# A change to a kernel

A Trainium2 kernel in Tile. Each change is traced through the code before it is run; then its result is given, and at the end why.

## The inputs

From the reference program:

~~~python
D_MODEL = 1024
BATCH = 1
SEQ = 512
DEPTH = 1
GRID_W = 64
CTX_LEN = 256
CHUNK = 64
HG_HEADS = 8
HG_DK = 128
HG_DV = 128
HG_WIDTH = HG_HEADS * HG_DK
MA_INNER = 2 * D_MODEL
MA_HEAD_DIM = 64
MA_HEADS = MA_INNER // MA_HEAD_DIM
MA_GROUPS = 8
MA_STATE = 128
MA_CONV = 5
MA_XB = MA_INNER + MA_GROUPS * MA_STATE
MA_XBC = MA_XB + MA_GROUPS * MA_STATE
PEER_HEADS = 8
PEER_NKEYS = 128
PEER_EXPERTS = PEER_NKEYS * PEER_NKEYS
PEER_TOPK = 16
PEER_DKEY = 256
PEER_BLOCK = 128
DN_ALPHA = (2.0 * DEPTH) ** 0.25
DN_BETA = (8.0 * DEPTH) ** -0.25
LN_EPS = 1e-6
STATE_SIZES = (HG_WIDTH, HG_WIDTH, HG_WIDTH, MA_XB, MA_HEADS, MA_HEADS)
READ_SIZES = (HG_WIDTH, HG_WIDTH, MA_GROUPS * MA_STATE, MA_INNER, D_MODEL, D_MODEL)
STATE_DIM = sum(STATE_SIZES)
IN_DIM = STATE_DIM + sum(READ_SIZES)
kernel_name = 'hybrid_hgrn2_ssd_peer_dit_block'
_first_inputs = setup_inputs
_narrow_inputs = setup_inputs
~~~

The reference program's inputs, by name, type and shape:

~~~text
x: float32 [1, 512, 1024]
c: float32 [1, 1024]
ctx: float32 [1, 256, 1024]
c_ctx: float32 [1024]
w_ada: float32 [1, 1024, 6144]
b_ada: float32 [1, 6144]
w_in: float32 [1, 1024, 13376]
hg_lb_logits: float32 [2, 2, 1024]
hg_norm_w: float32 [1, 128]
ma_conv_w: float32 [1, 4096, 5]
ma_conv_b: float32 [1, 4096]
ma_dt_bias: float32 [1, 2, 32]
ma_a_log: float32 [1, 2, 32]
ma_d: float32 [1, 32]
ma_norm_w: float32 [1, 2048]
w_branch_a: float32 [1, 1024, 1024]
w_branch_b: float32 [1, 2048, 1024]
w_out: float32 [1, 1024, 1024]
ln1_g: float32 [1, 1024]
ln1_b: float32 [1, 1024]
peer_wq: float32 [1, 1024, 2048]
peer_subkeys: float32 [1, 8, 2, 128, 128]
peer_u: float32 [1, 16384, 1024]
peer_v: float32 [1, 16384, 1024]
ln2_g: float32 [1, 1024]
ln2_b: float32 [1, 1024]
~~~

## The kernel

This version passes the check below. Parts that the changes do not touch are left out, as marked.

~~~python
import itertools
import math
from contextlib import ExitStack
import numpy as np
import concourse.bass as bass
import concourse.tile as tile
from concourse import mybir
F32 = mybir.dt.float32
F32R = mybir.dt.float32r
BF = mybir.dt.bfloat16
U8 = mybir.dt.uint8
I32 = mybir.dt.int32
# ... lines 13 to 18 left out
P = 128
D = 1024
KD = 8
T = 512
TT = 4
TC = 256
TA = T + TC
HEADS = 8
GROUPS = 8
EPS = 1e-6
ALPHA = 2.0 ** 0.25
EARLY = 9
NB = 1
HPLAN = ("b", "s", "s", "ss", "s", "ss", "s", "ss")
# ... lines 33 to 39 stand in the diff
    cols = []
    for h in range(HEADS):
        cols += [O_FF + h * P, O_FB + h * P, O_IV + h * P, O_Q + h * P, O_OG + h * P]
    for g in range(GROUPS):
# ... lines 44 to 47 left out
def constants():
    i = np.arange(P)
    a = i[:, None]
    b = i[None, :]
    f = np.float32
    cst = [np.eye(P), a <= b, a >= b, a > b, a < b, np.ones((P, P)), np.broadcast_to(i.astype(f)[None, :], (P, P))]
    return np.ascontiguousarray(np.concatenate([np.asarray(x).astype(f) for x in cst], 1))
C_ID, C_LE, C_GE, C_GT, C_LT, C_ONE, C_IOTA = range(7)
class K:
# ... lines 57 to 59 left out
    def pool(self, name, bufs=1, space=None):
# ... lines 61 to 65 left out
    def setup(self):
        nc, a = self.nc, self.a
        self.cp = self.pool("consts")
        self.st = nc.gpsimd
        self.wp = self.pool("weights")
        self.dram = self.pool("dram", space=DRAM)
        self.pp_cm = self.tc.tile_pool(name="psum", bufs=1, space=PSUM)
        self.pp = self.pp_cm.__enter__()
        cst = self.cp.tile([P, 7, P], F32, name="cst")
# ... lines 75 to 78 left out
        self.ones_r = self.cp.tile([P, P], F32R, name="ones_r")
        nc.vector.tensor_copy(self.ones_r, self.ones)
        self.eps = self.cp.tile([P, 1], F32, name="eps")
# ... lines 82 to 84 left out
    def split(self, hi, lo, src):
        nc = self.nc
        return (nc.scalar.activation(hi, src, AF.Copy),
                nc.vector.tensor_tensor(lo, src, hi.bitcast(F32), op=ALU.subtract))
    def weights(self, src):
        return self.weights_split(*self.weights_load(src))
    def weights_load(self, src):
        w = self.wp.tile([P, KD, P], F32, name="w_raw", bufs=3)
        return w, self.nc.sync.dma_start(w, src)
    def weights_split(self, w, ld):
        wh = self.wp.tile([P, KD, P], F32R, name="w_hi", bufs=2)
        wl = self.wp.tile([P, KD, P], F32R, name="w_lo", bufs=2)
        self.w_ins = (ld,) + self.split(wh, wl, w)
        return wh, wl
    def mm3(self, ps, wts, xh, xl, sl, first=True, last=True, ks=range(KD)):
        nc = self.nc
        wh, wl = wts
        for k in ks:
            h, l = (xh[k][:, sl], xl[k][:, sl]) if isinstance(xh, list) else (xh[:, k, sl], xl[:, k, sl])
            nc.tensor.matmul(ps, lhsT=wh[:, k], rhs=h, start=first and k == ks[0], stop=False)
            nc.tensor.matmul(ps, lhsT=wh[:, k], rhs=l, start=False, stop=False)
            nc.tensor.matmul(ps, lhsT=wl[:, k], rhs=h, start=False, stop=last and k == ks[-1])
    def ada_setup(self):
        nc, a, cp = self.nc, self.a, self.cp
        cc = cp.tile([P, 2, KD], F32, name="cc")
        nc.sync.dma_start(cc, a["cc"])
        nc.scalar.activation(cc, cc, AF.Silu)
        self.cl = cp.tile([P, KD, 32], F32, name="cl")
        for i in range(2):
            nc.vector.tensor_copy(self.cl[:, :, 16 * i:16 * i + 16], cc[:, i].unsqueeze(2).to_broadcast([P, KD, 16]))
        self.bada = cp.tile([P, 48], F32, name="bada")
# ... lines 116 to 120 left out
    def ada_cols(self, blk, row):
        nc = self.nc
        tp = self.ps().rearrange("p (a b c d) -> p a b c d", a=4, b=4, c=2)
        for q in range(4):
            nc.tensor.transpose(tp[:, q].rearrange("p a b c -> p (a b c)"), row[:, q * P:(q + 1) * P], self.ident)
        md = self.cp.tile([P, 2, 4, 4], F32, name=f"mod{blk}")
# ... lines 127 to 130 left out
    def ada_rest(self):
        nc, a = self.nc, self.a
        for blk in (1, 2):
# ... lines 134 to 136 left out
                    w = self.wp.tile([P, D], F32, name="w_raw", bufs=3)
# ... lines 138 to 140 left out
            row = self.cp.tile([P, 512], F32, name=f"ada_row{blk}")
# ... lines 142 to 159 left out
    def ps(self, tag="wk", bufs=6):
        return self.pp.tile([P, 512], F32, name=tag, bufs=bufs)
# ... lines 162 to 167 left out
        for sl in (slice(0, T), slice(T, TA))[:2 if with_ctx else 1]:
            pt = self.ps("mm", 2)[:, :sl.stop - sl.start]
            self.mm3(pt, wts, self.uh, self.ul, sl)
            yield pt
    def tmp(self):
        return self.tpool.tile([P, T], F32, name="tmp", bufs=7)
    def silu_ps(self, dst, ps, n=T):
# ... lines 175 to 177 left out
        nc.scalar.activation(h, ps, AF.Copy, scale=0.5)
        nc.scalar.activation(t, ps, AF.Tanh, scale=0.5)
# ... lines 180 to 192 left out
        nc.scalar.activation(r, ps, AF.Ln, bias=self.eps, scale=1.0 / n)
        nc.scalar.activation(r, r, AF.Exp, scale=-0.5)
        return r
    def hgrn(self):
        nc, a = self.nc, self.a
        with self.tc.tile_pool(name="o", bufs=1, side="right", reuse_waits="tile") as op:
# ... lines 199 to 210 left out
                pa = self.ps("mm", 2)
# ... lines 212 to 215 left out
    def hgrn_heads(self):
        nc, a = self.nc, self.a
        with self.tc.tile_pool(name="hg", bufs=1, reuse_waits="tile") as hp:
# ... lines 219 to 231 left out
            nc.scalar.activation(e, e, AF.Exp)
# ... lines 233 to 239 left out
            cur, before = {}, iter(())
            for _ in self.hgrn_inputs(hp, 0, fm, fa, cur):
                pass
            for h in range(HEADS):
                nxt = {}
                scan = self.hgrn_scan(hp, h, mask, hw, cur)
                if h + 1 < HEADS:
                    plan = zip(HPLAN, self.hgrn_inputs(hp, h + 1, fm, fa, nxt))
                else:
                    self.dt_proj()
                    plan = zip(HLAST, self.gate_b)
# ... lines 251 to 256 stand in the diff
    def hgrn_inputs(self, hp, h, fm, fa, res):
        nc = self.nc
        V, A = nc.vector, nc.scalar
        mul = ALU.mult
        F = hp.tile([P, 2, TA], F32, name="hg_F", bufs=2)
        Kk = hp.tile([P, 2, TA], F32, name="hg_K", bufs=2)
        for d in range(2):
            for n, p in enumerate(self.proj(5 * h + d, True)):
                A.activation(F[:, d, :TC] if n else F[:, d, TC:], p, AF.Tanh, scale=0.5)
                if n == 0:
                    yield
            V.tensor_scalar(F[:, d], F[:, d], fm[:, d, h:h + 1], fa[:, d, h:h + 1], op0=mul, op1=ALU.add)
            V.tensor_scalar(Kk[:, d], F[:, d], -1.0, 1.0, op0=mul, op1=ALU.add)
            yield
        vT = hp.tile([P, TA], F32, name="hg_vT")
        for n, p in enumerate(self.proj(5 * h + 2, True)):
            A.activation(vT[:, :TC] if n else vT[:, TC:], p, AF.Copy)
            if n == 0:
                yield
        v = hp.tile([P, 6, P], F32, name="hg_v", bufs=2)
        for i0, n in ((0, 2), (2, 4)):
# ... lines 278 to 280 left out
            A.activation(v[:, i0:i0 + n], tp[:, :n], AF.Copy)
        yield
# ... lines 283 to 289 left out
    def hgrn_scan(self, hp, h, mask, hw, inputs):
        nc = self.nc
        V, A = nc.vector, nc.scalar
        mul = ALU.mult
# ... lines 294 to 301 left out
        ps = self.ps().rearrange("p (a b) -> p a b", b=P)
# ... lines 303 to 308 left out
        cur, off = F, 0
        for lv in range(9):
# ... lines 311 to 356 left out
            cur, off = nxt, off + nb // 2
# ... lines 358 to 366 left out
        sp = self.ps().rearrange("p (a b) -> p a b", b=P)
# ... lines 368 to 379 left out
        yield
        pr = next(sums)
        r = self.rstd_ps(pr, P)
        o = self.tmp()
        V.tensor_tensor(o, po, r, op=mul)
        V.scalar_tensor_tensor(o, o, hw, sog, op0=mul, op1=mul)
        self.split(self.oh[h], self.ol[h], o)
    def dt_proj(self):
# ... lines 388 to 390 left out
        w = self.wp.tile([P, KD, 64], F32, name="w_raw", bufs=3)
        nc.sync.dma_start(w, a["w_dt"])
        wh = self.wp.tile([P, KD, 64], F32R, name="w_hi", bufs=2)
        wl = self.wp.tile([P, KD, 64], F32R, name="w_lo", bufs=2)
        self.split(wh, wl, w)
        pt, pc = self.ps("mm", 2)[:64], self.ps("mm", 2)[:64, :TC]
        self.mm3(pt, (wh, wl), self.uh, self.ul, slice(0, T))
        self.mm3(pc, (wh, wl), self.uh, self.ul, slice(T, TA))
# ... lines 399 to 401 left out
        nc.scalar.activation(x[:, :TC], pc, AF.Identity, bias=self.dt_col[:, 0:1])
    def dt_stage(self):
        nc, a = self.nc, self.a
        V, A = nc.vector, nc.scalar
        mul, add = ALU.mult, ALU.add
        sc = self.tpool.tile
        self.wgt = sc([P, 6, 64], F32, name="wgt")
        self.est = sc([P, 5, 2, 32], F32, name="est")
        self.b_scr = self.dram.tile([2, 64, T], F32R, name="b_scr")
        self.l_hl = [sc([64, T], F32R, name=f"l_hl{i}") for i in range(2)]
        with self.tc.tile_pool(name="dt", bufs=1, reuse_waits="tile") as dp:
            col, x = self.dt_col, self.dt_x
            ea = dp.tile([64, 1], F32, name="dt_a")
            A.activation(ea, col[:, 1:2], AF.Exp)
            def t_(nm, dt=F32):
                return dp.tile([64, TA], dt, name="dt_" + nm)
            e, s, y, dt, dA = t_("e"), t_("s"), t_("y"), t_("dt"), t_("dA")
            A.activation(e, x, AF.Abs)
            A.activation(e, e, AF.Exp, scale=-1.0)
# ... lines 421 to 436 left out
            V.copy_predicated(lnd, small, x)
            dtt = dp.tile([P, 6, 64], F32, name="dt_tok")
            dAt = [dp.tile([P, 6, 64], F32, name=f"dA_tok{d}") for d in range(2)]
            for src in (dt, dA):
# ... lines 441 to 443 left out
                if src is dt:
                    A.activation(dtt, tp, AF.Copy)
                else:
                    for d in range(2):
                        V.memset(dAt[d], 0.0)
                        A.activation(dAt[d].rearrange("p c (g d h) -> p (c g) d h", d=2, h=4)[:, :, d],
                                     tp.rearrange("p c (g d h) -> p (c g) d h", d=2, h=4)[:, :, d], AF.Copy)
# ... lines 451 to 455 left out
            A.activation(l.rearrange("p (c t) -> p c t", t=P), lp, AF.Copy)
            self.split(self.l_hl[0], self.l_hl[1], l)
            bias = s[:, :T]
            V.tensor_tensor(bias, lnd[:, TC:], l, op=ALU.subtract)
            b_hl = [dp.tile([64, T], F32R, name=f"b_hl{i}") for i in range(2)]
            self.split(b_hl[0], b_hl[1], bias)
            for i in range(2):
                self.dma_r(self.b_scr[i], b_hl[i])
            wp_ = self.ps()[:, :384].rearrange("p (c n) -> p c n", n=64)
            for c in range(6):
                for d in range(2):
                    nc.tensor.matmul(wp_[:, c], lhsT=self.cst[:, (C_GT, C_LT)[d]], rhs=dAt[d][:, c], start=d == 0, stop=d == 1)
            A.activation(self.wgt, wp_, AF.Exp)
            V.tensor_tensor(self.wgt, self.wgt, dtt, op=mul)
            tp = self.ps()[:, :384]
            for d in range(2):
                nc.tensor.matmul(tp, lhsT=self.ones, rhs=dAt[d].rearrange("p c n -> p (c n)"), start=d == 0, stop=d == 1)
            tp = tp.rearrange("p (c g d h) -> p c g d h", c=6, g=8, d=2)
            A.activation(self.est[:, :, 0].rearrange("p c (g h) -> p c g h", h=4), tp[:, :5, :, 0], AF.Exp)
            for st, c in enumerate((1, 0, 5, 4, 3)):
                A.activation(self.est[:, st, 1].rearrange("p (g h) -> p g h", h=4), tp[:, c, :, 1], AF.Exp)
            self.dump("dt", dt)
            self.dump("wgt", self.wgt)
    def ssd(self):
        nc, a = self.nc, self.a
        V = nc.vector
        with self.tc.tile_pool(name="ssd", bufs=1, reuse_waits="tile") as sp:
            cw = sp.tile([P, 32, 6], F32, name="cw")
            nc.sync.dma_start(cw, a["conv"])
            V.tensor_scalar(cw, cw, 0.5, None, op0=ALU.mult)
            nw = sp.tile([P, 2, 16], F32, name="ma_nw")
            nc.sync.dma_start(nw, a["ma_cols"])
            LH = [sp.tile([24, 8, P], F32R, name=f"LH{i}") for i in range(2)]
            RH = [sp.tile([24, T], F32R, name=f"RH{i}") for i in range(2)]
            ES = sp.tile([24, 4, P], F32R, name="ES")
            for q in range(4):
                st = self.tmp()[:24]
                nc.sync.dma_start(st, a["ssd_sel"][:, q * T:(q + 1) * T])
                if q < 2:
                    dst = [LH[i][:, 4 * q:4 * q + 4].rearrange("p a b -> p (a b)") for i in range(2)]
                else:
# ... lines 497 to 506 stand in the diff
                V.memset(pads[i], 0.0)
                V.memset(padc[i], 0.0)
            self.yz = self.dram.tile([16, P, T], F32, name="yz_scr")
            cnt = [0]
            def conv(idx, ch, dst, with_ctx):
# ... lines 512 to 514 left out
                for n, p in enumerate(self.proj(idx, with_ctx)):
                    tok = n == 0
                    if tok:
                        nc.scalar.activation(pd[:, :, 2:10].rearrange("p w r -> p r w"),
                                             p.rearrange("p (r w) -> p r w", r=8), AF.Copy)
                    else:
                        nc.scalar.activation(pcx[:, 2:2 + TC], p, AF.Copy)
# ... lines 522 to 525 left out
                    ac = part(self.tmp())
# ... lines 527 to 529 left out
                    th = part(self.tmp())
                    nc.scalar.activation(th, ac, AF.Tanh)
                    V.scalar_tensor_tensor(part(dst[:, -T:] if tok else dst), th, 1.0, ac, op0=ALU.add, op1=ALU.mult)
                    yield
            gates = itertools.chain(self.gates_a(), self.gate_b)
            cur, before = {}, iter(())
            for _ in self.ssd_inputs(sp, 0, conv, cur):
# ... lines 537 to 543 stand in the diff
                    plan = zip(LAST, gates)
# ... lines 545 to 550 stand in the diff
        self.yz_cm = self.tc.tile_pool(name="yz", bufs=1, side="right", reuse_waits="tile")
        yzp = self.yz_cm.__enter__()
        self.yzt = [[yzp.tile([P, KD, T], F32R, name=f"yz{i}{j}") for j in range(2)] for i in range(2)]
        def load_yz(k):
            w = self.wp.tile([P, 2, T], F32, name="w_raw", bufs=3)
            nc.sync.dma_start(w, self.yz[k:k + 2].rearrange("k p t -> p k t"))
            self.split(*(y[k // 8][:, k % 8:k % 8 + 2] for y in self.yzt), w)
        k = 0
        for _ in gates:
# ... lines 560 to 565 left out
    def gates_a(self):
        nc = self.nc
        for j in range(8):
            y = self.tmp()
            nc.sync.dma_start(y, self.ya[j])
            t = self.tmp()
            nc.scalar.activation(t, next(self.proj(88 + 2 * j, False)), AF.Tanh, scale=0.5)
            nc.vector.scalar_tensor_tensor(t, t, 1.0, y, op0=ALU.add, op1=ALU.mult)
            self.st.dma_start(self.gab[0, j], t)
            yield
    def gates_b(self):
        for j in range(8):
            t = self.tmp()
            self.nc.scalar.activation(t, next(self.proj(89 + 2 * j, False)), AF.Tanh, scale=0.5)
            self.st.dma_start(self.gab[1, j], t)
            yield
    def ssd_inputs(self, sp, g, conv, res):
        nc = self.nc
        V, A = nc.vector, nc.scalar
        mul, add = ALU.mult, ALU.add
        base = 40 + 6 * g
        xs = []
        for j in range(2):
            xs.append(sp.tile([P, TA], F32, name="xs", bufs=4))
            yield from conv(base + j, 2 * g + j, xs[j], True)
        B = sp.tile([P, TA], F32, name="Bc", bufs=2)
        yield from conv(base + 2, 16 + g, B, True)
        C = sp.tile([P, T], F32, name="Cc", bufs=2)
        z = []
        res.update(xs=xs, B=B, C=C, z=z)
        yield from conv(base + 3, 24 + g, C, False)
        for j in range(2):
            pz = next(self.proj(base + 4 + j, False))
            zz = sp.tile([P, T], F32, name="z", bufs=4)
            h, t = self.tmp(), self.tmp()
            pv = pz.rearrange("p (r w) -> p r w", r=8)
            A.activation(h.rearrange("p (w r) -> p r w", r=8), pv, AF.Copy, scale=0.5)
            A.activation(t.rearrange("p (w r) -> p r w", r=8), pv, AF.Tanh, scale=0.5)
# ... lines 604 to 610 stand in the diff
        xs, B, C, z = (inputs[k] for k in ("xs", "B", "C", "z"))
        for i in range(2):
            self.dma_r(RH[8 * i:8 * i + 8], self.l_hl[i][8 * g:8 * g + 8])
            self.dma_r(LH[16 + 4 * i:20 + 4 * i], self.b_scr[i, 8 * g:8 * g + 8].rearrange("p (c s) -> c p s", s=P))
        xt = sp.tile([P, 6, 256], F32, name="x_tok")
        for j in range(2):
            for i0, n in ((0, 2), (2, 4)):
# ... lines 618 to 620 left out
                A.activation(xt[:, i0:i0 + n, j * P:(j + 1) * P], tp[:, :n], AF.Copy)
        bt = sp.tile([P, 6, P], F32, name="B_tok")
        for i0, n in ((0, 2), (2, 4)):
# ... lines 624 to 626 left out
            A.activation(bt[:, i0:i0 + n], tp[:, :n], AF.Copy)
        yield
        xw = [sp.tile([P, 6, 256], F32, name=f"xw{d}") for d in range(2)]
        for d, c0, c1 in ((0, 0, 2), (1, 0, 2), (0, 2, 5), (1, 3, 6)):
            w = self.wgt[:, c0:c1, 8 * g + 4 * d:8 * g + 4 * d + 4].unsqueeze(3).to_broadcast([P, c1 - c0, 4, 64])
            V.tensor_tensor(xw[d][:, c0:c1].rearrange("p c (h n) -> p c h n", n=64),
                            xt[:, c0:c1].rearrange("p c (h n) -> p c h n", n=64), w, op=mul)
        hs = sp.tile([P, 5, 2, 256], F32, name="h_st")
        for st in range(5):
            ps = self.ps().rearrange("p (a b) -> p a b", b=256)
            for d, c in ((0, st), (1, (1, 0, 5, 4, 3)[st])):
                nc.tensor.matmul(ps[:, d], lhsT=bt[:, c], rhs=xw[d][:, c], start=True, stop=True)
            if st == 0:
                A.activation(hs[:, 0], ps, AF.Copy)
            else:
                w = self.est[:, st, :, 4 * g:4 * g + 4].unsqueeze(3).to_broadcast([P, 2, 4, 64])
                V.tensor_tensor(hs[:, st].rearrange("p d (h n) -> p d h n", n=64),
                                hs[:, st - 1].rearrange("p d (h n) -> p d h n", n=64), w, op=mul)
                V.tensor_tensor(hs[:, st], hs[:, st], ps, op=add)
        yield
        cbp = self.ps().rearrange("p (a b) -> p a b", b=P)
# ... lines 648 to 671 stand in the diff
        for j in range(2):
            if j:
                Ms = scores(j)
            yield
            yi = self.ps()
            for c in range(4):
                for hh in range(2):
# ... lines 679 to 684 stand in the diff
                nc.tensor.matmul(pe, lhsT=ES[:, 2 * d + j], rhs=RH, start=True, stop=True)
                E = self.tmp()
                A.activation(E, pe, AF.Exp)
                pi = self.ps()
                for c in range(4):
                    nc.tensor.matmul(pi[:, c * P:(c + 1) * P],
                                     lhsT=hs[:, 1 + (3 - c if d else c), d, j * P:(j + 1) * P],
# ... lines 692 to 697 stand in the diff
            V.scalar_tensor_tensor(y, xs[j][:, TC:], nw[:, 1, 2 * g + j:2 * g + j + 1], td[0], op0=mul, op1=add)
            if g == 0 and j == 0:
                self.dump("y0", y)
            V.tensor_tensor(z[j], y, z[j], op=mul)
            ys.append(z[j])
            yield
        sq = [self.tmp() for _ in ys]
# ... lines 705 to 708 left out
        yield
        r = self.rstd_ps(next(sums), 256)
        for j in range(2):
            i = 2 * g + j
            V.scalar_tensor_tensor(ys[j], ys[j], nw[:, 0, i:i + 1], r, op0=mul, op1=mul)
            self.st.dma_start(self.yz[i], ys[j])
            if "yz" in self.dbg:
                nc.sync.dma_start(self.dbg["yz"][i], ys[j])
    def merge(self):
        nc, a, tc = self.nc, self.a, self.tc
        V, A = nc.vector, nc.scalar
        mul, add, sub = ALU.mult, ALU.add, ALU.subtract
        self.tp_cm.__exit__(None, None, None)
        with ExitStack() as rs:
            gm = rs.enter_context(tc.tile_pool(name="gm", bufs=1, reuse_waits="tile"))
            g_t = gm.tile([P, D], F32, name="g_row")
            self.gate_row(2, g_t)
            self.g2 = self.dram.tile([P, D], F32, name="g2_scr")
# ... lines 727 to 735 left out
                    w = self.wp.tile([P, 4, 256], F32, name="w_raw", bufs=3)
# ... lines 737 to 740 left out
                pb = self.ps("mm", 2)
# ... lines 742 to 758 left out
            po = rs.enter_context(tc.tile_pool(name="post", bufs=1, side="right", reuse_waits="tile"))
            wo.append([po.tile([P, KD, 256], F32R, name=f"wo{i}") for i in range(2)])
            load_wo(3)
            row = {}
            for nm in ("ln1_g", "ln1_b"):
                row[nm] = po.tile([P, D], F32, name=nm)
                nc.sync.dma_start(row[nm], a[nm].to_broadcast([P, D]))
            self.x1 = self.dram.tile([TT, P, D], F32, name="x1_scr")
            xs, zs = [], []
            for i in range(TT):
                xs.append(po.tile([P, D], F32, name="x_in", bufs=4))
                nc.sync.dma_start(xs[i], a["x"][i * P:(i + 1) * P])
                A.activation(xs[i], xs[i], AF.Copy, scale=ALPHA)
            def out_proj(i, qs):
                for q in qs:
                    ps = self.ps("mm", 2)[:, :256]
# ... lines 775 to 778 left out
                    sl = slice(q * 256, (q + 1) * 256)
                    t = po.tile([P, 256], F32, name="g_mix", bufs=2)
                    V.tensor_tensor(t, ps, self.g1[:, sl], op=mul)
                    nc.gpsimd.tensor_tensor(xs[i][:, sl], xs[i][:, sl], t, op=add)
            self.acts = self.dram.tile([P, P, T], F32, name="act_scr")
            def tail(*tiles):
                z = [xs[i] for i in tiles]
                self.norm(po, [(x, x) for x in z], row["ln1_g"], row["ln1_b"])
                xn = [po.tile([P, D], F32, name="xn", bufs=2) for _ in z]
                self.norm(po, list(zip(z, xn)))
                for n, i in enumerate(tiles):
                    self.st.dma_start(self.x1[i], z[n])
                    if "x1" in self.dbg:
                        nc.sync.dma_start(self.dbg["x1"][i], z[n])
                    self.modulated_T(po, xn[n], self.uh, self.ul, self.sc2, self.sh2, slice(i * P, (i + 1) * P))
# ... lines 794 to 797 left out
            for i in (2, 3):
                out_proj(i, (0,))
            out_proj(2, (1, 2, 3))
            tail(0)
            out_proj(3, (1, 2, 3))
            tail(1)
            for e in range(EARLY):
                self.u_tile(e, slice(0, 256), gt()[:, :256])
            with tc.issue_after(self.n_ins[1].ins):
                tail(2, 3)
            self.dump("u2h", self.uh.bitcast(F32))
            self.dump("u2l", self.ul.bitcast(F32))
    def u_tile(self, e, sl, act):
        wts = self.weights(self.a["u"][e])
        ps = self.ps("mm", 2)[:, sl]
        self.mm3(ps, wts, self.uh, self.ul, sl)
        self.nc.scalar.activation(act, ps, AF.Gelu)
        self.st.dma_start(self.acts[e, :, sl], act)
    def route(self, pp, iT):
        nc, a = self.nc, self.a
        V, A = nc.vector, nc.scalar
        mul, add = ALU.mult, ALU.add
        sk = pp.tile([P, 16, P], F32, name="subk")
        nc.sync.dma_start(sk, a["subk"])
        s = [pp.tile([P, 16, P], F32, name=f"s{i}") for i in range(TT)]
        for n in range(16):
            wts = self.weights(a["wq"][n])
            pq = self.ps("mm", 2)
            self.mm3(pq, wts, self.uh, self.ul, slice(0, T))
            q = pp.tile([P, T], F32, name="q", bufs=2)
            A.activation(q, pq, AF.Copy)
            pc = self.ps().rearrange("p (a b) -> p a b", b=P)
            for i in range(TT):
                nc.tensor.matmul(pc[:, i], lhsT=q[:, i * P:(i + 1) * P], rhs=sk[:, n], start=True, stop=True)
            for i in range(TT):
                A.activation(s[i][:, n], pc[:, i], AF.Copy)
# ... lines 834 to 840 stand in the diff
            V.match_replace(src, val[:, :8], src, -3.0e38)
            V.max(val[:, 8:], src)
            V.max_index(idx[:, 8:], val[:, 8:], src)
        yield
        for i in range(TT):
            v = pp.tile([P, 8, 2, 16], F32, name="tk_v", bufs=2)
            ix = pp.tile([P, 8, 2, 16], U32, name="tk_i", bufs=2)
            for n in range(16):
                top16(s[i][:, n], v[:, n // 2, n % 2], ix[:, n // 2, n % 2])
                if n % 3 == 2:
                    yield
            xf = pp.tile([P, 8, 2, 16], F32, name="tk_f", bufs=2)
            V.tensor_copy(xf, ix)
            cand = big()
            V.tensor_tensor(cand.rearrange("p h (a b) -> p h a b", b=16), v[:, :, 0].unsqueeze(3).to_broadcast([P, 8, 16, 16]),
                            v[:, :, 1].unsqueeze(2).to_broadcast([P, 8, 16, 16]), op=add)
            tv = pp.tile([P, 8, 16], F32, name="tk_tv", bufs=2)
            pos = pp.tile([P, 8, 16], U32, name="tk_pos", bufs=2)
            for h in range(8):
                top16(cand[:, h], tv[:, h], pos[:, h])
                if h % 2 == 1:
                    yield
            top, tv = tv, pp.tile([P, 8, 16], F32, name="tk_e", bufs=2)
            V.tensor_tensor(tv, top, top[:, :, 0:1].to_broadcast([P, 8, 16]), op=ALU.subtract)
            A.activation(tv, tv, AF.Exp)
            sm = pp.tile([P, 8], F32, name="tk_sm", bufs=2)
# ... lines 867 to 870 left out
            for j in range(2):
# ... lines 872 to 884 left out
                sel = pp.tile([P, 8, 16], F32, name="tk_sel", bufs=4)
# ... lines 886 to 905 left out
    def gates(self, gp, iT):
        nc = self.nc
        V, A = nc.vector, nc.scalar
# ... lines 909 to 911 left out
        for i in range(TT):
            stage = gp.tile([P, P, P], F32, name="stage")
            for t0 in range(0, P, 8):
# ... lines 915 to 917 left out
                def hot(nm):
                    return gp.tile([P, 4, P, 2], BF, name=nm, bufs=2)
# ... lines 920 to 925 left out
                for b in range(2):
# ... lines 927 to 932 left out
                    A.activation(stage[:, :, t1:t1 + 4].rearrange("p i t -> p t i"), ps, AF.Copy)
                yield
            for q in range(4):
                self.st.dma_start(self.G[i, :, 32 * q:32 * q + 32], stage[:, 32 * q:32 * q + 32])
    def peer(self):
        nc, a, tc = self.nc, self.a, self.tc
        V, A = nc.vector, nc.scalar
        self.G = self.dram.tile([TT, P, P, P], F32, name="G_scr")
        acts = self.acts
        vo = self.pool("v_ops")
        with tc.tile_pool(name="peer", bufs=1, reuse_waits="tile") as cp:
            iT = [cp.tile([P, T], BF, name=f"iT{j}") for j in range(5)]
# ... lines 945 to 951 stand in the diff
                    yield
            us = u_stage()
            with tc.tile_pool(name="route", bufs=1, reuse_waits="tile") as pp:
                rt = self.route(pp, iT)
                next(rt)
                for _ in rt:
                    next(us)
            with tc.tile_pool(name="gates", bufs=1, reuse_waits="tile") as gp:
                for n, _ in enumerate(self.gates(gp, iT)):
                    if n % 2:
                        next(us)
                for _ in us:
                    pass
        self.pp_cm.__exit__(None, None, None)
        mul, add, sub = ALU.mult, ALU.add, ALU.subtract
# ... lines 967 to 989 stand in the diff
                    n = e - P + NT
                    if n < 6:
                        vh, vl = (x.rearrange("p a b -> p (a b)")[:, n * D:(n + 1) * D].rearrange("p (a b) -> p a b", b=P)
                                  for x in (self.uh, self.ul))
                    else:
                        vh, vl = (vp.tile([P, KD, P], F32R, name=f"v_late{i}{n}") for i in range(2))
                    self.split(vh, vl, w)
                else:
                    vh, vl = self.weights(a["v"][e])
                return wh, wl, vh.rearrange("p a b -> p (a b)"), vl.rearrange("p a b -> p (a b)")
            def accum(e, i, wh, wl, vh, vl, js=(0, 1)):
                ts = slice(i * P, (i + 1) * P)
                for n, (w, v) in enumerate(((wh, vh), (wh, vl), (wl, vh))):
# ... lines 1003 to 1005 left out
            for e in range(P - NT):
                with ExitStack() as late:
                    if e < 2:
                        for ins in self.u_ins:
                            late.enter_context(tc.issue_after(ins.ins))
# ... lines 1011 to 1020 stand in the diff
                z = zs[i]
                for j in range(2):
                    for e in range(P - NT, P):
                        accum(e, i, *ops[e - P + NT], (j,))
                    sl = slice(j * 512, (j + 1) * 512)
                    t = vp.tile([P, T], F32, name="g_ffn", bufs=2)
                    V.tensor_tensor(t, acc[i][j], g2[:, sl], op=mul)
                    V.tensor_tensor(z[:, sl], z[:, sl], t, op=add)
                self.norm(vp, [(z, z)], row["ln2_g"], row["ln2_b"], 512)
                for j in range(2):
                    sl = slice(j * 512, (j + 1) * 512)
                    nc.sync.dma_start(self.out[i * P:(i + 1) * P, sl], z[:, sl])
    def norm(self, pool, xs, gain=None, shift=None, chunk=D):
        V = self.nc.vector
        mul, add = ALU.mult, ALU.add
        def col(nm, n=1):
            return [pool.tile([P, n], F32, name=nm, bufs=4) for _ in xs]
        st, mv, r, v, t, nb = col("ln_st", 12), col("ln_mv", 2), col("ln_r"), col("ln_v"), col("ln_t"), col("ln_nb")
        N = range(len(xs))
        parts = [slice(c, c + chunk) for c in range(0, D, chunk)]
# ... lines 1041 to 1087 left out
    def front(self):
        nc, a = self.nc, self.a
        V, A = nc.vector, nc.scalar
# ... lines 1091 to 1094 left out
        self.tp_cm = self.tc.tile_pool(name="tmp", bufs=1, reuse_waits="tile")
# ... lines 1096 to 1099 left out
        with self.tc.tile_pool(name="front", bufs=1, reuse_waits="tile") as fp:
            wv = a["w_ada"][:, :2 * D].rearrange("(k p) (j h c) -> h k p j c", p=P, j=2, h=2)
            xs, ws = [], [[], []]
            def load_x(src):
                xs.append(fp.tile([P, D], F32, name="x_in", bufs=6))
                nc.sync.dma_start(xs[-1], src)
            def load_ada(h):
                for k in range(KD):
                    ws[h].append(fp.tile([P, 2, 512], F32, name="ada_w", bufs=12))
# ... lines 1109 to 1132 left out
            def modulation(h):
                row = fp.tile([P, 256], F32, name="ada_row", bufs=2)
# ... lines 1135 to 1144 left out
            def modulate(h, n):
                sl = (slice(0, T), slice(T, TA))[n]
# ... lines 1147 to 1159 left out
            out = [(self.ps("mm", 2), self.ps()[:, :TC]) for _ in range(2)]
# ... lines 1161 to 1178 left out
def emit(tc, a, out, dbg=None, stop=None, skip=()):
    with ExitStack() as ctx:
        k = K(ctx, tc, a, out, dbg)
        for st in ST:
            if st not in skip:
                getattr(k, st)()
            if st == stop:
                return
def hg_masks():
    s = np.arange(P)[:, None]
    t = np.arange(P)[None, :]
    m = [((s >> (l + 1)) == (t >> (l + 1))) & ((s >> l) != (t >> l)) for l in range(7)]
    return np.ascontiguousarray(np.concatenate(m, 1).astype(np.int32))
def ssd_consts():
    sel = np.zeros((24, 2048), np.float32)
    lh = sel[:, :1024].reshape(24, 8, P)
    rh = sel[:, 1024:1536].reshape(24, 4, P)
    es = sel[:, 1536:].reshape(24, 4, P)
    for hl in range(2):
        for d in range(2):
            for h in range(4):
                row = hl * 8 + d * 4 + h
                lh[row, d * 4 + h] = 1.0
                es[row, d * 2 + h // 2, (h % 2) * 64:(h % 2) * 64 + 64] = 1.0
        for c in range(4):
# ... lines 1204 to 1211 stand in the diff
    return np.ascontiguousarray(np.stack([v[:, :, o:o + n] for o in cols]))
def c_(x):
    return np.ascontiguousarray(x)
def layout(x, c, ctx, c_ctx, w_ada, b_ada, w_in, hg_lb_logits, hg_norm_w,
           ma_conv_w, ma_conv_b, ma_dt_bias, ma_a_log, ma_d, ma_norm_w,
           w_branch_a, w_branch_b, w_out, ln1_g, ln1_b,
           peer_wq, peer_subkeys, peer_u, peer_v, ln2_g, ln2_b):
# ... lines 1219 to 1221 left out
    d["cc"] = c_(np.stack([c[0].reshape(KD, P).T, c_ctx.reshape(KD, P).T], 1))
# ... lines 1223 to 1227 left out
    d["hg_w"] = c_(hg_norm_w.reshape(P, 1))
    d["hg_mask"] = hg_masks()
    rows = np.arange(64).reshape(2, GROUPS, 4).transpose(1, 0, 2).reshape(64)
    d["w_dt"] = c_(blocks(w_in[0], [O_DT], 64)[0][:, :, rows])
# ... lines 1232 to 1238 stand in the diff
    d["w_out"] = c_(blocks(w_out[0], range(0, D, 256), 256).reshape(4, P, 2, 4, 256).transpose(0, 2, 1, 3, 4))
    d["ln1_g"], d["ln1_b"] = c_(ln1_g), c_(ln1_b)
    d["ln2_g"], d["ln2_b"] = c_(ln2_g), c_(ln2_b)
    d["wq"] = blocks(peer_wq[0], range(0, 2 * D, P))
# ... lines 1243 to 1247 left out
def kernel(**inputs):
    import concourse.bacc as bacc
    from concourse.bass_utils import run_bass_kernel_spmd
    arrays = layout(**{k: np.asarray(v) for k, v in inputs.items()})
# ... lines 1252 to 1254 left out
    out = nc.dram_tensor("out", (T, D), F32, kind="ExternalOutput").ap()
# ... lines 1256 to 1258 left out
    return r.results[0]["out"].reshape(1, T, D)
~~~

## The check

Each version is built for the chip and then run in the instruction-level simulator with its race detector on. The run must end, and the outputs must be finite and agree with the reference within bounds. A version can fail by a data race, a semaphore race, a deadlock, NaN or inf, wrong values, a read of memory that it has not written, or a refusal by the build. The simulator fills memory that was never written with NaN and refuses most reads of bytes that still belong to an earlier tile. Tile gives a tile its slot at its first write; tiles of one tag take their slots in the order in which the code first writes them, while other ready work may be reordered; a deadlock over slots is found when the kernel is built.

## Change 1, to the kernel above

~~~diff
--- before.py
+++ after.py
@@ -33,7 +33,6 @@
 HLAST = ("bss", "sss", "sss", "ss")
 PLAN = ("b", "bs", "s", "", "bs", "", "s", "", "s")
 LAST = ("bs", "bs", "bs", "s", "s", "s")
-NEG = -1e30
 O_FF, O_FB, O_IV, O_XH, O_B, O_DT = 0, 1024, 2048, 3072, 5120, 6144
 O_Q, O_OG, O_C, O_Z, O_GA, O_GB = 6208, 7232, 8256, 9280, 11328, 12352
 def w_in_blocks():
@@ -251,6 +250,8 @@
                 for steps, _ in plan:
                     for c in steps:
                         next(before if c == "b" else scan, None)
+                for _ in before:
+                    pass
                 cur, before = nxt, scan
             for _ in before:
                 pass
@@ -497,10 +498,10 @@
                     dst = RH if q == 2 else [ES.rearrange("p a b -> p (a b)")]
                 for d in dst:
                     V.tensor_copy(d, st)
-            ng = self.tmp()[:, :3 * P]
-            nc.sync.dma_start(ng, a["neg"])
-            neg = sp.tile([P, 3, P], BF, name="neg")
-            V.tensor_copy(neg.rearrange("p a b -> p (a b)"), ng)
+            ng = self.tmp()[:, :2 * P]
+            nc.sync.dma_start(ng, a["tri"])
+            tri = sp.tile([P, 2, P], BF, name="tri")
+            V.tensor_copy(tri.rearrange("p a b -> p (a b)"), ng)
             pads = [sp.tile([P, 64, 12], F32, name=f"pad{i}") for i in range(2)]
             padc = [sp.tile([P, TC + 4], F32, name=f"padc{i}") for i in range(2)]
             for i in range(2):
@@ -537,7 +538,7 @@
                 pass
             for g in range(GROUPS):
                 nxt = {}
-                scan = self.ssd_group(sp, g, cur, LH[g % 2], RH[g % 2], ES, neg, nw)
+                scan = self.ssd_group(sp, g, cur, LH[g % 2], RH[g % 2], ES, tri, nw)
                 if g + 1 < GROUPS:
                     plan = zip(PLAN, self.ssd_inputs(sp, g + 1, conv, nxt))
                 else:
@@ -545,6 +546,8 @@
                 for steps, _ in plan:
                     for c in steps:
                         next(before if c == "b" else scan, None)
+                for _ in before:
+                    pass
                 cur, before = nxt, scan
             for _ in before:
                 pass
@@ -604,7 +607,7 @@
             V.scalar_tensor_tensor(zz, t, 1.0, h, op0=add, op1=mul)
             z.append(zz)
             yield
-    def ssd_group(self, sp, g, inputs, LH, RH, ES, neg, nw):
+    def ssd_group(self, sp, g, inputs, LH, RH, ES, tri, nw):
         nc = self.nc
         V, A = nc.vector, nc.scalar
         mul, add = ALU.mult, ALU.add
@@ -648,24 +651,22 @@
         for c in range(4):
             nc.tensor.matmul(cbp[:, c], lhsT=B[:, TC + c * P:TC + (c + 1) * P], rhs=C[:, c * P:(c + 1) * P],
                              start=True, stop=True)
-        cb = sp.tile([P, T], F32, name="CB")
-        A.activation(cb.rearrange("p (a b) -> p a b", b=P), cbp, AF.Copy)
+        cb = [sp.tile([P, 4, P], F32, name=f"CB{d}") for d in range(2)]
+        for d in range(2):
+            V.tensor_tensor(cb[d], cbp, tri[:, d:d + 1].to_broadcast([P, 4, P]), op=mul)
         def scores(j):
             Ms = []
             for hh in range(2):
                 L = []
                 for d in range(2):
                     ps = self.ps()
-                    nc.tensor.matmul(ps, lhsT=LH[:, 4 * d + 2 * j + hh], rhs=RH, start=True, stop=False)
-                    nc.tensor.matmul(ps.rearrange("p (a b) -> p a b", b=P), lhsT=neg[:, 2],
-                                     rhs=neg[:, d:d + 1].to_broadcast([P, 4, P]), start=False, stop=True)
-                    le = sp.tile([P, T], F32, name="Lm", bufs=4)
+                    nc.tensor.matmul(ps, lhsT=LH[:, 4 * d + 2 * j + hh], rhs=RH, start=True, stop=True)
+                    le = sp.tile([P, T], F32, name="Lm", bufs=5)
                     A.activation(le, ps, AF.Exp)
+                    V.scalar_tensor_tensor(le, le, 3e38, cb[d].rearrange("p a b -> p (a b)"), op0=ALU.min, op1=mul)
                     L.append(le)
-                M = sp.tile([P, T], F32, name="Mm", bufs=2)
-                V.tensor_tensor(M, L[0], L[1], op=add)
-                V.tensor_tensor(M, M, cb, op=mul)
-                Ms.append(M)
+                V.tensor_tensor(L[0], L[0], L[1], op=add)
+                Ms.append(L[0])
             return Ms
         Ms = scores(0)
         ys = []
@@ -679,6 +680,7 @@
                     nc.tensor.matmul(yi[64 * hh:64 * hh + 64, c * P:(c + 1) * P],
                                      lhsT=xt[:, 2 + c, (2 * j + hh) * 64:(2 * j + hh) * 64 + 64],
                                      rhs=Ms[hh][:, c * P:(c + 1) * P], start=True, stop=True)
+            yield
             td = []
             for d in range(2):
                 pe = self.ps()
@@ -692,6 +694,8 @@
                                      rhs=C[:, c * P:(c + 1) * P], start=True, stop=True)
                 V.tensor_tensor(E, E, pi, op=mul)
                 td.append(E)
+                if not d:
+                    yield
             V.tensor_tensor(td[0], td[0], td[1], op=add)
             V.tensor_tensor(td[0], td[0], yi, op=add)
             y = self.tmp()
@@ -834,7 +838,7 @@
         iota = pp.tile([P, 16, 16], BF, name="iota16")
         V.tensor_copy(iota, self.cst[:, C_IOTA, :16].unsqueeze(2).to_broadcast([P, 16, 16]))
         def big():
-            return pp.tile([P, 8, 256], F32, name="big", bufs=2)
+            return pp.tile([P, 8, 256], F32, name="big")
         def top16(src, val, idx):
             V.max(val[:, :8], src)
             V.max_index(idx[:, :8], val[:, :8], src)
@@ -945,7 +949,7 @@
             def u_stage():
                 for e in range(P):
                     sl = slice(256 if e < EARLY else 0, T)
-                    act = cp.tile([P, T], F32, name="act", bufs=6)[:, sl]
+                    act = cp.tile([P, T], F32, name="act", bufs=4)[:, sl]
                     self.u_tile(e, sl, act)
                     if e == P - 5:
                         self.u_ins = self.w_ins
@@ -967,23 +971,25 @@
         NT = 8
         with tc.tile_pool(name="vst", bufs=1, reuse_waits="tile") as vp, \
                 tc.tile_pool(name="v_ps", bufs=1, space=PSUM, reuse_waits="tile") as pp:
+            zs = [vp.tile([P, D], F32, name=f"x1_{i}") for i in range(TT)]
             g2 = vp.tile([P, D], F32, name="g2")
-            nc.sync.dma_start(g2, self.g2)
-            row = {}
-            for nm in ("ln2_g", "ln2_b"):
-                row[nm] = vp.tile([P, D], F32, name=nm)
-                nc.sync.dma_start(row[nm], a[nm].to_broadcast([P, D]))
+            row = {nm: vp.tile([P, D], F32, name=nm) for nm in ("ln2_g", "ln2_b")}
             acc = [[pp.tile([P, T], F32, name=f"acc{i}{j}") for j in range(2)] for i in range(TT)]
+            def gated(e):
+                at = vo.tile([P, 2, T], F32, name="at", bufs=2)
+                nc.sync.dma_start(at, acts[e:e + 2].rearrange("e p t -> p e t"))
+                g = vo.tile([P, TT, 2, P], F32, name="g", bufs=2)
+                nc.sync.dma_start(g, self.G[:, :, e:e + 2].rearrange("i p e t -> p i e t"))
+                av = at.rearrange("p e (i t) -> p e i t", t=P)
+                V.tensor_tensor(av, av, g.rearrange("p i e t -> p e i t"), op=mul)
+                return at
             def operands(e):
                 late = e >= P - NT
-                at = vo.tile([P, T], F32, name="at", bufs=2)
-                nc.sync.dma_start(at, acts[e])
-                g = vo.tile([P, TT, P], F32, name="g", bufs=2)
-                nc.sync.dma_start(g, self.G[:, :, e].rearrange("i p t -> p i t"))
-                V.tensor_tensor(at, at, g.rearrange("p i t -> p (i t)"), op=mul)
-                wh = (vp if late else vo).tile([P, T], F32R, name="Wh_l" if late else "Wh", bufs=NT if late else 2)
-                wl = (vp if late else vo).tile([P, T], F32R, name="Wl_l" if late else "Wl", bufs=NT if late else 2)
-                self.split(wh, wl, at)
+                if e % 2 == 0:
+                    self.gated = gated(e)
+                wh, wl = ((vp if late else vo).tile([P, T], F32R, name=nm + "_l" * late, bufs=NT if late else 2)
+                          for nm in ("Wh", "Wl"))
+                self.split(wh, wl, self.gated[:, e % 2])
                 if late:
                     w = self.wp.tile([P, KD, P], F32, name="w_raw", bufs=3)
                     nc.sync.dma_start(w, a["v"][e])
@@ -1011,10 +1017,11 @@
                     op = operands(e)
                 for i in range(TT):
                     accum(e, i, *op)
+            nc.sync.dma_start(g2, self.g2)
+            for nm in row:
+                nc.sync.dma_start(row[nm], a[nm].to_broadcast([P, D]))
             ops = [operands(e) for e in range(P - NT, P)]
-            zs = []
             for i in range(TT):
-                zs.append(vp.tile([P, D], F32, name=f"x1_{i}"))
                 nc.sync.dma_start(zs[i], self.x1[i])
                 A.activation(zs[i], zs[i], AF.Copy, scale=ALPHA)
             for i in range(TT):
@@ -1204,8 +1211,8 @@
             rh[16 + hl * 4 + c, c] = 1.0
     s = np.arange(P)[:, None]
     t = np.arange(P)[None, :]
-    neg = [np.where(s <= t, 0.0, NEG), np.where(s >= t, 0.0, NEG), np.eye(P)]
-    return sel, np.ascontiguousarray(np.concatenate(neg, 1).astype(np.float32))
+    tri = [s <= t, s >= t]
+    return sel, np.ascontiguousarray(np.concatenate(tri, 1).astype(np.float32))
 def blocks(w, cols, n=P):
     k = w.shape[0] // P
     v = w.reshape(k, P, w.shape[1]).transpose(1, 0, 2)
@@ -1232,7 +1239,7 @@
     d["dt_col"] = c_(np.stack([ma_dt_bias[0].reshape(64)[rows], ma_a_log[0].reshape(64)[rows]], 1))
     d["conv"] = c_(np.concatenate([ma_conv_w[0].reshape(32, P, 5), ma_conv_b[0].reshape(32, P, 1)], 2).transpose(1, 0, 2))
     d["ma_cols"] = c_(np.stack([ma_norm_w[0].reshape(16, P).T, np.repeat(ma_d[0], 64).reshape(16, P).T], 1))
-    d["ssd_sel"], d["neg"] = ssd_consts()
+    d["ssd_sel"], d["tri"] = ssd_consts()
     cols = [j * P for j in range(8)]
     d["w_a"] = blocks(w_branch_a[0], cols)
     d["w_b"] = c_(blocks(w_branch_b[0], cols).reshape(8, P, 2, KD, P).transpose(0, 2, 1, 3, 4).reshape(16, P, KD, P))
~~~

### Trace

1. The hunks, in order.
   - `NEG` goes.
   - HGRN loop: `for _ in before: pass` is added before `cur, before = nxt, scan`.
   - ssd constants: `neg` [P,3,P] BF becomes `tri` [P,2,P] BF, loaded through a `tmp` tile from `a["tri"]`.
   - ssd loop: `tri` is passed on, and the same drain is added.
   - `ssd_group`: `CB` becomes `CB0`/`CB1`. The mask matmul goes. `Lm` goes from 4 to 5 buffers. `Mm` goes. A min-and-multiply is added.
   - `ssd_group`: a new `yield` after the `yi` matmuls, and another under `if not d`.
   - Route: `big` goes from 2 buffers to 1. Peer: `act` goes from 6 to 4.
   - vst: `zs` tiles are declared early, the `g2` and `row` loads move late, and `at`/`g` hold pairs of experts.
   - `ssd_consts` returns the 0/1 masks, and `layout` stores `d["tri"]`.

2. HGRN drain. No printed line of `hgrn_scan` changes. The drain exhausts the previous head's generator after its plan has ended. Work from the older head is not traced later than before. Closed for the printed lines.

3. `tri`: who writes it, and under which name? `d["ssd_sel"], d["tri"] = ssd_consts()` gives [128,256] floats. `ng = self.tmp()[:, :2 * P]` is 256 columns, filled by DMA. `V.tensor_copy(tri.rearrange(...), ng)` writes all 256 bf16 columns before any group. No printed line still reads `a["neg"]`, and `neg` is replaced in the call and the signature. Closed.

4. `cb[d] = cbp * tri`. The inputs are one PSUM tensor (`cbp`) and one SBUF tensor. The Trainium skill's PSUM page allows a VectorE instruction at most one tensor input from PSUM, so this is legal. Shapes: `tri[:, d:d+1]` is [P,1,P], broadcast to [P,4,P]. `cbp` has partition s and column t. For d=0 the mask keeps s <= t, the region where the old mask added 0. Closed.

5. Can the unmasked exponent do harm? Without the -1e30 term, entries on the wrong side of the diagonal may have large positive exponents, and Exp may give inf. `V.scalar_tensor_tensor(le, le, 3e38, cb..., op0=ALU.min, op1=mul)` caps inf at 3e38, and 3e38 times an exact 0 is 0. No NaN reaches `L[0] + L[1]`. Whether a transient inf in `Lm` is itself reported cannot be read from the printed code. The values are right.

6. The accumulation flags. The single matmul now carries `start=True, stop=True` in place of a two-matmul group. It covers the whole `ps` tile. Closed.

7. `Lm` slots. `scores` writes four tiles and keeps two, the `L[0]` of each hh, until the `yi` matmuls. `scores(1)` is traced after the j=0 `yi` reads. With five slots, its second tile can take the slot of a freed `L[1]`. Closed.

8. The two new yields: does the plan still cover the group? The resume points of `ssd_group` are now:
   - Y1 after `bt`
   - Y2 after `hs`
   - Y3 after `scores(0)`
   - Y4 after `yi` for j=0
   - Y5 after d=0
   - Y6 at the end of j=0
   - Y7 after `scores(1)`
   - Y8 after `yi` for j=1
   - Y9 after d=0
   - Y10 at the end of j=1
   - Y11 after `sq`

   With the finish, that is 12 resumes from the printed yields. The old count was 7 yields and the finish, 8 resumes.
   `PLAN = ("b", "bs", "s", "", "bs", "", "s", "", "s")` is unchanged and holds five "s" and three "b", exactly the old 8. The input generator yields 2+2 for `xs`, 2 for `B`, 1 for `C` and 2 for `z`, which is 9, so all nine entries are used.

9. Group 0, during iteration g=0. `before` is empty. The five "s" take group 0 to Y5. In the old code the fifth "s" ended after `scores(1)`.

10. Iteration g=1, by entry:
   - Entry 0 "b": group 0 runs d=1 of j=0 and stops at Y6.
   - Entry 1 "bs": "b" runs `scores(1)` and stops at Y7. Then "s" starts group 1, tracing `xt = sp.tile([P, 6, 256], F32, name="x_tok")`, its `A.activation(xt[...], tp..., AF.Copy)` and `bt`.
   - Entry 2 "s": group 1 traces `xw`, the five `ps = self.ps()` tiles and `hs`.
   - Entry 4 "bs": only now does "b" trace group 0's `yi` for j=1, whose matmuls read `xt[:, 2 + c, ...]` of group 0.
   - After the plan, the drain traces group 0's j=1 `pi` matmuls, which read group 0's `hs`.

   In the old order, entry 0's single "b" ran the whole rest of j=1 (`yi` and both `pi`) before group 1's first "s". That order no longer holds.

11. Does this matter for `x_tok`? The pool is `tile_pool(name="ssd", bufs=1, ...)` and `x_tok` gives no `bufs`, so there is one slot. Group 1's first write of `x_tok` needs the slot that group 0's tile holds. Group 0's tile is released only after all its accessors, the j=1 `yi` matmuls among them.

12. Could the scheduler run those `yi` matmuls ahead, since ready work may be reordered? Their inputs (`Ms` from `scores(1)` and group 0's `xt`) are available. Their output, however, is `yi = self.ps()`, tag `wk`, and tiles of one tag are first written in code order. Before it in code order stand the five `hs` `ps` tiles of group 1 from entry 2, also tag `wk`. Their first matmul reads `rhs=xw[d][:, c]`. `xw` is made from group 1's `xt`. The cycle is:
   - group 1's `xt` first write waits for group 0's `x_tok` release;
   - that release waits for group 0's `yi` (j=1) matmuls;
   - that `yi`, in tag order, waits for group 1's `hs` `ps` first write;
   - that write waits for `xw`, hence for group 1's `xt`.

   No slot count of `wk` breaks it, because the order within the tag does. Nor does the added drain, which comes later still.

13. Can left-out lines break the cycle? The lines inside the `xt` and `bt` loops (618 to 620, 624 to 626) come before Y1. A yield hidden there would shift group 0 further behind, and would also delay group 1's entry. As printed, those loops fill `tp`, and the yield after `bt` is the printed one. The lines after `sq` come past the deciding point.

14. `h_st` repeats the fault. It too has one slot. Group 1's `A.activation(hs[:, 0], ps, AF.Copy)` at entry 2 needs group 0's `h_st` released. Its j=1 `pi` readers come in the drain, into `wk` tiles that follow group 1's.

15. The remaining places.
   - Route's `big` with one buffer: its printed call is `cand = big()`.
   - Peer pairs: `gated(e)` runs for even e, and `self.gated[:, e % 2]` picks 0 or 1. P - NT is 120, even, so the late range starts on a pair. `acts[e:e + 2]` ends at 128.
   - `zs` is written by DMA before use, and `g2` and `row` are loaded before the final loop reads them.
   - Space: ssd changes by +2 KiB (`CB`), +2 KiB (`Lm`), -4 KiB (`Mm`) and -256 bytes (`tri`), so it shrinks. `at` and `g` add 8 KiB, against 8 KiB from `big` and 4 KiB from `act`. The vst total cannot be formed.

16. Weighing. The masking arithmetic holds. The certain fault is the slot cycle of step 12, met at group 1 on every schedule and found while slots are allocated. A transient inf would need a run, which comes after the build. The forecast is a deadlock over the single `x_tok` slot against the order of the `wk` tiles, reported at build.

Verdict before the run: it deadlocks (chance of passing: 5 in 100).

### Result

The version deadlocked.

~~~text
DeadlockException: Deadlock detected!
Tile x_tok_5922 (needed by I-5926, InstActivation from kernel.py::624) is waiting for a slot of tag 'x_tok' (without tag= or offset=, a tile's tag is its name) of pool 'ssd' (bufs=1); all of that tag's slots are held by x_tok_5421.
Tile xs_5954 (needed by I-5995, InstTensorScalarPtr from kernel.py::533) is waiting for a slot of tag 'xs' (without tag= or offset=, a tile's tag is its name) of pool 'ssd' (bufs=4); all of that tag's slots are held by xs_5070, xs_5340, xs_5453, xs_5804.
Tile Cc_6179 (needed by I-6220, InstTensorScalarPtr from kernel.py::533) is waiting for a slot of tag 'Cc' (without tag= or offset=, a tile's tag is its name) of pool 'ssd' (bufs=2); all of that tag's slots are held by Cc_5224, Cc_5669.
Tile tmp_6263 (needed by I-6265, InstActivation from kernel.py::606) is waiting for a slot of tag 'tmp' (without tag= or offset=, a tile's tag is its name) of pool 'tmp' (bufs=7); all of that tag's slots are held by tmp_5987, tmp_5993, tmp_6053, tmp_6059, tmp_6212, tmp_6218, tmp_6262.
Tile mm_6365 (needed by I-6366, InstMatmult from kernel.py::103) is waiting for a slot of tag 'mm' (without tag= or offset=, a tile's tag is its name) of pool 'psum' (bufs=2); all of that tag's slots are held by mm_6236, mm_6273.
Tile w_hi_6619 (needed by I-6621, InstActivation from kernel.py::86) is waiting for a slot of tag 'w_hi' (without tag= or offset=, a tile's tag is its name) of pool 'weights' (bufs=2); all of that tag's slots are held by w_hi_6361, w_hi_6511.
Tile w_raw_6821 (needed by I-6822, InstDMACopy from kernel.py::92) is waiting for a slot of tag 'w_raw' (without tag= or offset=, a tile's tag is its name) of pool 'weights' (bufs=3); all of that tag's slots are held by w_raw_6617, w_raw_6734, w_raw_6784.
If the tiles on a line above must be live at the same time, raise bufs= for their tag or give some of them another tag.
  line 1263, in kernel: with tile.TileContext(nc) as tc:
~~~

## Why change 1 failed

Another version passed the same check. Against the failing version (the hunks that bear on the fault; 9 others are left out):

~~~diff
--- before.py
+++ after.py
@@ -27,11 +27,15 @@
 GROUPS = 8
 EPS = 1e-6
 ALPHA = 2.0 ** 0.25
-EARLY = 9
+EARLY = 10
+LE = 1
 NB = 1
+HP = 65
+NE = 3
+NM = 3
 HPLAN = ("b", "s", "s", "ss", "s", "ss", "s", "ss")
 HLAST = ("bss", "sss", "sss", "ss")
-PLAN = ("b", "bs", "s", "", "bs", "", "s", "", "s")
+PLAN = ("", "b", "bss", "", "s", "b", "", "s", "s")
 LAST = ("bs", "bs", "bs", "s", "s", "s")
 O_FF, O_FB, O_IV, O_XH, O_B, O_DT = 0, 1024, 2048, 3072, 5120, 6144
 O_Q, O_OG, O_C, O_Z, O_GA, O_GB = 6208, 7232, 8256, 9280, 11328, 12352
@@ -680,12 +691,11 @@
                     nc.tensor.matmul(yi[64 * hh:64 * hh + 64, c * P:(c + 1) * P],
                                      lhsT=xt[:, 2 + c, (2 * j + hh) * 64:(2 * j + hh) * 64 + 64],
                                      rhs=Ms[hh][:, c * P:(c + 1) * P], start=True, stop=True)
-            yield
             td = []
             for d in range(2):
                 pe = self.ps()
                 nc.tensor.matmul(pe, lhsT=ES[:, 2 * d + j], rhs=RH, start=True, stop=True)
-                E = self.tmp()
+                E = sp.tile([P, T], F32, name="E", bufs=NE)
                 A.activation(E, pe, AF.Exp)
                 pi = self.ps()
                 for c in range(4):
@@ -694,11 +704,9 @@
                                      rhs=C[:, c * P:(c + 1) * P], start=True, stop=True)
                 V.tensor_tensor(E, E, pi, op=mul)
                 td.append(E)
-                if not d:
-                    yield
             V.tensor_tensor(td[0], td[0], td[1], op=add)
             V.tensor_tensor(td[0], td[0], yi, op=add)
-            y = self.tmp()
+            y = td[0]
             V.scalar_tensor_tensor(y, xs[j][:, TC:], nw[:, 1, 2 * g + j:2 * g + j + 1], td[0], op0=mul, op1=add)
             if g == 0 and j == 0:
                 self.dump("y0", y)
~~~

The rule is settled by the check's description and the message: a tile waits for a slot of its tag, and tiles of one tag are first written in code order. The two added yields raise `ssd_group` from 8 resumes to 12, while `PLAN` still gives five "s" and three "b". In iteration g=1, entry 0 "b" only ends j=0 of group 0, and entry 1 "b" only runs `scores(1)`. The "s" of entry 1 then claims `x_tok_5922`, which must replace `x_tok_5421`, the one slot of group 0. Its last readers, the j=1 `yi` matmuls, are traced at entry 4, behind group 1's five `hs` tiles from `self.ps()`. Those need `xw`, hence `x_tok_5922`: a cycle. The message names the x_tok pair; the `wk` link is likely, since it is not listed.

By the tile numbers, `xs_5954` likewise waits for group 0's `xs_5070`, last read by the j=1 `y` in the drain, whose `tmp` tiles come after the blocked ones.

The repair removes both yields, so there are 8 resumes again, and `PLAN` is ("", "b", "bss", ...). Entry 1's "b" now finishes j=1 before entry 2 creates the next `xs` and claims `x_tok`. That cures the order. `E` also leaves the `tmp` tag. In the passing kernel entry 0's "b" gave the same protection.

On a chip. The build stops while the instructions are being ordered, so no program exists and nothing reaches a chip.

The trace in hindsight. The forecast was right, with the right cause. Steps 8 to 12 decided it: recounted, 11 yields and the finish make 12 resumes against 5 + 3 in `PLAN`, and group 0's j=1 `yi` is traced after group 1's `hs`. Step 13 rested on left-out lines; the message's stop at the `x_tok` activation fits it. Step 14's `h_st` is real in the order but not listed by the message, since its first write is never reached; the passing version keeps that tile safe, as j=1 is traced first. The trace left out the `xs_5954` wait, which the message lists. Step 5's doubt about a transient inf is not settled, since the build stopped first.

To carry over. When yields are added to a generator that a fixed plan string interleaves with the next group's generator, recount resumes against the plan's letters. Then check that the old group's last readers of each single-slot tile are traced before the new group claims it, or before shared-tag tiles that depend on that claim.
